# A change to a kernel

A Trainium2 kernel in Tile. Each change is traced through the code before it is run; then its result is given, and at the end why.

## The inputs

From the reference program:

~~~python
D_MODEL = 2048
BATCH = 1
SEQ = 256
DEPTH = 2
DIFF_HEADS = 8
DIFF_HEAD_DIM = 64
DIFF_WIDTH = DIFF_HEADS * 2 * DIFF_HEAD_DIM
PARTIAL_ROPE_DIM = DIFF_HEAD_DIM // 4
MLA_HEADS = 8
MLA_Q_RANK = 512
MLA_KV_RANK = 256
MLA_NOPE_DIM = 128
MLA_ROPE_DIM = 64
MLA_V_DIM = 128
MLA_WIDTH = MLA_HEADS * MLA_V_DIM
IN_SIZES = (DIFF_WIDTH, DIFF_WIDTH, DIFF_WIDTH, MLA_Q_RANK, MLA_KV_RANK, MLA_ROPE_DIM, D_MODEL, D_MODEL)
IN_COLS = 3 * DIFF_WIDTH + MLA_Q_RANK + MLA_KV_RANK + MLA_ROPE_DIM + 2 * D_MODEL
D_FF = -((-8 * D_MODEL) // (3 * 256)) * 256
PLE_DIM = 256
ROPE_THETA = 500000.0
Q_BLOCK = 128
NORM_EPS = 1e-6
SUBLN_EPS = 1e-5
kernel_name = 'hybrid_diffattn_mla_gated_encoder'
_drawn_inputs = setup_inputs
def setup_inputs(seed: int = 0) -> dict:
    key = jax.random.key(seed)
    ks = iter(jax.random.split(key, 32))
    f32 = jnp.float32
    def w(shape, fan_in):
        return jax.random.normal(next(ks), shape, f32) * (fan_in ** -0.5)
    def gain(shape):
        return 1.0 + 0.02 * jax.random.normal(next(ks), shape, f32)
    x = jax.random.normal(next(ks), (BATCH, SEQ, D_MODEL), f32)
    p = jax.random.normal(next(ks), (DEPTH, BATCH, SEQ, PLE_DIM), f32)
    offsets = jax.random.randint(next(ks), (BATCH, 1), 0, SEQ, dtype=jnp.int32)
    positions = jnp.arange(SEQ, dtype=jnp.int32)[None, :] + offsets
    return {
        'x': x,
        'p': p,
        'positions': positions,
        'g_mix': gain((DEPTH, D_MODEL)),
        'w_in': w((DEPTH, D_MODEL, IN_COLS), D_MODEL),
        'lambda_q1': 0.1 * jax.random.normal(next(ks), (DEPTH, DIFF_HEAD_DIM), f32),
        'lambda_k1': 0.1 * jax.random.normal(next(ks), (DEPTH, DIFF_HEAD_DIM), f32),
        'lambda_q2': 0.1 * jax.random.normal(next(ks), (DEPTH, DIFF_HEAD_DIM), f32),
        'lambda_k2': 0.1 * jax.random.normal(next(ks), (DEPTH, DIFF_HEAD_DIM), f32),
        'g_subln': gain((DEPTH, 2 * DIFF_HEAD_DIM)),
        'g_q_latent': gain((DEPTH, MLA_Q_RANK)),
        'w_q_up': w((DEPTH, MLA_Q_RANK, MLA_HEADS * (MLA_NOPE_DIM + MLA_ROPE_DIM)), MLA_Q_RANK),
        'g_kv_latent': gain((DEPTH, MLA_KV_RANK)),
        'w_kv_up': w((DEPTH, MLA_KV_RANK, MLA_HEADS * (MLA_NOPE_DIM + MLA_V_DIM)), MLA_KV_RANK),
        'w_branch_diff': w((DEPTH, DIFF_WIDTH, D_MODEL), DIFF_WIDTH),
        'w_branch_mla': w((DEPTH, MLA_WIDTH, D_MODEL), MLA_WIDTH),
        'w_out': w((DEPTH, D_MODEL, D_MODEL), D_MODEL),
        'g_ffn': gain((DEPTH, D_MODEL)),
        'w_gate_up': w((DEPTH, D_MODEL, 2 * D_FF), D_MODEL),
        'w_down': w((DEPTH, D_FF, D_MODEL), D_FF),
        'w_ple_in': w((DEPTH, PLE_DIM, D_MODEL), PLE_DIM),
        'g_ple': gain((DEPTH, D_MODEL)),
        'w_ple_gate': w((DEPTH, D_MODEL, D_MODEL), D_MODEL),
        'g_final': gain((D_MODEL,)),
    }
def setup_inputs(seed=0):
    import zlib
    import numpy as np
    out = dict(_drawn_inputs(seed))
    spreads = {}
    factors = {'g_mix': 3.196,
     'g_subln': 5.048,
     'g_q_latent': 8.0,
     'g_kv_latent': 8.0,
     'g_ffn': 3.364,
     'g_ple': 153.422,
     'g_final': 23.891}
    for name, (base, spread) in spreads.items():
        noise = np.random.default_rng([zlib.crc32(name.encode()), seed]).standard_normal(out[name].shape)
        drawn = base * np.exp(spread * noise) if base else spread * noise
        out[name] = jnp.asarray(drawn.astype(out[name].dtype))
    for name, factor in factors.items():
        out[name] = (out[name] * factor).astype(out[name].dtype)
    return out
~~~

## The kernel

This version passes the check below. Parts that the changes do not touch are left out, as marked.

~~~python
import itertools
import math
from contextlib import ExitStack
import numpy as np
import concourse.bass as bass
import concourse.tile as tile
from concourse import mybir
from concourse._compat import with_exitstack
from concourse.masks import make_identity
F32 = mybir.dt.float32
F32R = mybir.dt.float32r
I32 = mybir.dt.int32
AF = mybir.ActivationFunctionType
ALU = mybir.AluOpType
AX = mybir.AxisListType
P = 128
T = 256
DM = 2048
NC = DM // P
DEPTH = 2
DH = 8
MH = 8
QR = 512
KVR = 256
DFF = 5632
NF = DFF // P
PLE = 256
THETA = 500000.0
EPS = 1e-6
SUB_EPS = 1e-5
MLA_SCALE = (128 + 64) ** -0.5
FF_PARTS = ((0, 14), (14, 28), (28, 44))
PT = 8
W_BUFS = 4
WARM = 8
BOTH = 14
PAD = 96 - 64 - 8
STEP = 48
GAPS = {("fa", 0): (8, 0), ("fc", 0): (48, 0), ("fa", 7): (0, 16)}
KR_GAP = 56
DIFF_SCALE = 0.125
NARROW_AT = 4
FIRST = 7
LATE = 3
PLACES = {24: ["N0"], 59: ["S0", "N1"], 112: ["S1", "T0"], 124: ["O0"], 148: ["S2", "T1"], 160: ["O1"], 176: ["S3", "T2"], 188: ["O2"], 210: ["S4", "T3"], 222: ["O3"], 234: ["S5", "T4"],
          240: ["O4"], 256: ["R0", "T5"], 268: ["S6", "O5"], 297: ["S7", "T6", "F0"], 337: ["O6", "T7"], 361: ["O7"], 416: ["S8"], 424: ["F4"], 428: ["F5"],
          432: ["F6", "S9"], 438: ["F7", "T8"], 480: ["S10", "T9"], 495: ["O9"]}
NO_SYNC = mybir.DependencyInfo(mybir.DependencyClass.NoSync, mybir.DependencyReason.DATA)
TWO_PI = 2.0 * math.pi
C1 = 6.28125
C2 = float(np.float32(math.floor((TWO_PI - C1) * 2.0**20) / 2.0**20))
C3 = float(np.float32(TWO_PI - C1 - C2))
ROUND = 12582912.0
PI_IN = float(np.nextafter(np.float32(math.pi), np.float32(0)))
@with_exitstack
def encoder(ctx, tc, x, p, positions, cols, lams, wq, wk, wv, wcq, wckv, wkr, wga, wgb,
            w_q_up, w_kn, w_v, w_bd, w_bm, w_out, w_gate, w_up, w_down, w_pin, w_pg, rope_c, out):
    nc = tc.nc
    V, A, PE = nc.vector, nc.scalar, nc.tensor
    PSUM = bass.MemoryType.PSUM
    pool = lambda name, bufs=1, **k: ctx.enter_context(tc.tile_pool(name=name, bufs=bufs, **k))
    const = pool("const")
    wts = pool("wts")
    tmp = pool("tmp")
    stat = pool("stat")
    ps_mm = pool("ps_mm", 4, space=PSUM)
    ps_s = pool("ps_s", 2, space=PSUM)
    ps_at = pool("ps_at", 2, space=PSUM)
    def scratch(tag, bufs, n=T):
        return tmp.tile([P, n], F32, tag=tag, name=tag, bufs=bufs)
    def bank(ps=ps_at, tag="at", name="at", shape=(P, 2 * T)):
        return ps.tile(list(shape), F32, tag=tag, name=name)
    def tt(o, a, b, op):
        return V.tensor_tensor(out=o, in0=a, in1=b, op=op)
    def stt(o, a, s, b, op0, op1):
        return V.scalar_tensor_tensor(out=o, in0=a, scalar=s, in1=b, op0=op0, op1=op1)
    def ts(o, a, s1, s2, op0, op1=ALU.bypass):
        return V.tensor_scalar(out=o, in0=a, scalar1=s1, scalar2=s2, op0=op0, op1=op1)
    ua = [const.tile([P, 2 * T], F32R, name=f"ua{j}") for j in range(NC)]
    ub = [const.tile([P, 2 * T], F32R, name=f"ub{j}") for j in range(NC)]
    def slot(name):
        def at(j, dt=F32):
            before, behind = GAPS.get((name, j), (0, 0))
            t = const.tile([P, before + 2 * T + behind], dt, tag=f"{name}{j}", name=f"{name}{j}")
            return t[:, before : before + 2 * T].rearrange("p (c t) -> p c t", c=2)
        return at
    fa, fb, fc = slot("fa"), slot("fb"), slot("fc")
    def operand(t):
        return t.rearrange("p c t -> p (c t)")
    xT = const.tile([P, NC, T], F32, name="xT")
    gcol = const.tile([P, cols.shape[1] + PAD], F32, name="gcol")[:, : cols.shape[1]]
    rc = const.tile([P, rope_c.shape[1]], F32, name="rc")
    nc.scalar.dma_start(gcol, cols)
    off = {}
    at = 0
    for name, n in COLS:
        off[name] = at
        at += n
    def g(name, i=0):
        return gcol[:, off[name] + i : off[name] + i + 1]
    ident = const.tile([P, P], F32, name="ident")
    make_identity(nc, ident)
    ones_r = const.tile([P, P], F32R, name="ones")
    ones = ones_r.bitcast(F32)
    V.memset(ones, 1.0)
    times = const.tile([P, 6], F32, name="times")
    for k, value in enumerate((4.0 / DM, -4.0 / DM, 4.0 * EPS, -4.0 * EPS, -0.5)):
        nc.gpsimd.memset(times[:, k : k + 1], value)
    halves = rc[:, 4 : 4 + P]
    aside = [fa(j) for j in range(5)]
    posi = aside[0][:, 0, :].bitcast(I32)
    posf = aside[0][:, 1, :]
    got = []
    def tables():
        V.tensor_copy(posf, posi)
        for i, name in enumerate("pm"):
# ... lines 117 to 127 left out
            cs = const.tile([P, T], F32, name="cos_" + name)
            sn = const.tile([P, T], F32, name="sin_" + name)
# ... lines 130 to 134 left out
    neg_lam = const.tile([P, DEPTH], F32, name="neg_lam")
    gsub = const.tile([P, DEPTH], F32, name="gsub")
    lam_s = const.tile([P, DEPTH, 2], F32, name="lam_s")
    lam_in = tmp.tile([P, 2, T], F32, tag="E", name="lam_in", bufs=2).rearrange("p l (f d) -> p l f d", f=4)
    def small_loads():
        for o, i in (
            (rc, rope_c),
            (posi, positions.to_broadcast([P, T])),
            (lam_in, lams.to_broadcast([P, DEPTH * 256]).rearrange("p (l f d) -> p l f d", l=DEPTH, f=4)),
        ):
            tc.keep_in_program_order(nc.sync.dma_start(o, i))
    def lambdas():
        prs = fb(2)
        for i in range(DEPTH):
            lam_init = 0.8 - 0.6 * math.exp(-0.3 * i)
            pr = prs[:, i, :128].rearrange("p (f d) -> p f d", f=2)
            tt(pr, lam_in[:, i, 0:2, :], lam_in[:, i, 2:4, :], ALU.mult)
            V.tensor_reduce(out=lam_s[:, i, :], in_=pr, axis=AX.X, op=ALU.add)
            A.activation(lam_s[:, i, :], lam_s[:, i, :], AF.Exp)
            tt(neg_lam[:, i : i + 1], lam_s[:, i, 1:2], lam_s[:, i, 0:1], ALU.subtract)
            ts(neg_lam[:, i : i + 1], neg_lam[:, i : i + 1], -lam_init, None, ALU.add)
            ts(gsub[:, i : i + 1], g("g_subln", i), 1.0 - lam_init, None, ALU.mult)
    def piece(src, n, high=0, low=0):
        w = wts.tile([P, PT * P], F32, tag="w32", name="w32", bufs=W_BUFS)
        lo = wts.tile([P, PT * P + 64], F32R, tag="wlo", name="wlo", bufs=3)[:, low : low + PT * P]
        if not step:
            step.append(wts.tile([P, STEP], F32, tag="step", name="step", bufs=1))
            nc.gpsimd.memset(step[0], 0.0)
        hi = wts.tile([P, PT * P + 64], F32R, tag="whi", name="whi", bufs=3)[:, high : high + PT * P]
# ... lines 164 to 170 left out
        for k in range(len(srcs)):
            s = slice(k * m, (k + 1) * m)
            last_split[:] = A.activation(hi[:, s], w[:, s], AF.Copy), tt(lo[:, s], w[:, s], hi[:, s].bitcast(F32), ALU.subtract)
        if chores:
            with after_splits():
                chores.pop(0)()
        return hi, lo
    def squared(c):
        for j in range(c // 2, c // 2 + 2):
            sq0.append(fb(j))
            A.activation(sq0[j], xT[:, 2 * j : 2 * j + 2, :], AF.Square)
            if j:
                tt(sq0[0], sq0[0], sq0[j], ALU.add)
    last_split, last_mm, chores, sq0, step, blocks, ordered, recent, late = [], [], [], [], [], [], [], [], []
    narrow_first = []
    def after_splits():
        stack = ExitStack()
        for i in last_split:
            stack.enter_context(tc.issue_after(i.ins))
        return stack
    def emit(acc, hi, lo, at, us, first, last, inside=None):
        for j, u in enumerate(us):
            s, start, stop = slice((at + j) * P, (at + j + 1) * P), first and j == 0, last and j == len(us) - 1
            lead = PE.matmul(acc, hi[:, s], u, start=start, stop=False)
            if inside and inside[0] == j:
                with tc.issue_after(lead.ins):
                    inside[1]()
            rest = PE.matmul(acc[:, T:], lo[:, s], u[:, :T], start=False, stop=stop)
            if blocks:
                behind(lead.ins, blocks[-1][1])
                behind(rest.ins, lead.ins)
            if ordered:
                blocks.append((lead.ins, rest.ins))
            if late and j == LATE:
                pair_, = late
                behind(pair_[0], recent[0][1])
                behind(pair_[1], pair_[0])
                behind(lead.ins, pair_[1])
                late.clear()
            recent[:] = [(lead.ins, rest.ins)]
            if inside and inside[0] == j:
                tc.keep_in_program_order(rest)
    def product(src, us, inside=None, new=False):
        acc = bank(ps_mm, "mm", "mm")
        n = len(us)
        for a in range(0, n, PT):
            m = min(PT, n - a)
            hi, lo = piece(src[:, a * P : (a + m) * P], m)
            emit(acc, hi, lo, 0, us[a : a + m], a == 0, a + m == n, inside and (inside[0] - a, inside[1]))
        if new:
            late[:] = recent
        return acc
    def pair(src, us):
        n = len(us)
        hi, lo = piece(src.rearrange("n p m -> p n m"), 2 * n)
        for j in range(2):
            acc = bank(ps_mm, "mm", "mm")
            emit(acc, hi, lo, j * n, us, True, True)
            yield acc
    def joined(acc, o=None):
        t = scratch("join", 3)
        A.activation(t, acc[:, T:], AF.Copy)
        o = scratch("a", 4) if o is None else o
        tt(o, acc[:, :T], t, ALU.add)
        return o
    def split(u, src, gain=None):
        hi, lo = u[:, :T], u[:, T:]
        if gain is None:
            return A.activation(hi, src, AF.Copy), tt(lo, src, hi.bitcast(F32), ALU.subtract)
        return A.activation(hi, src, AF.Copy, scale=gain), stt(lo, src, gain, hi.bitcast(F32), ALU.mult, ALU.subtract)
    def rsqrt(src, n, eps, width):
        v, y, a = (stat.tile([P, 2 * DH], F32, tag="r" + s, name="r" + s, bufs=2)[:, :width] for s in "vya")
        ts(v, src, 1.0 / n, eps, ALU.mult, ALU.add)
        ts(y.bitcast(I32), v.bitcast(I32), -0.5, 1597463007.0, ALU.mult, ALU.add)
        for _ in range(3):
            stt(a, y, -0.5, y, ALU.mult, ALU.mult)
            tt(a, a, v, ALU.mult)
            stt(y, a, 1.5, y, ALU.add, ALU.mult)
        return y
    def rsqrt_column(src, y, tag):
        c = stat.tile([P, 2], F32, tag="c" + tag, name="c" + tag, bufs=1)
        z = stat.tile([P, 1], F32, tag="z" + tag, name="z" + tag, bufs=1)
        h = stat.tile([P, 1], F32, tag="h" + tag, name="h" + tag, bufs=1)
        yield stt(c, times[:, :2], src, times[:, 2:4], ALU.mult, ALU.add)
        yield nc.gpsimd.tensor_tensor(out=z, in0=c[:, 0:1], in1=times[:, 4:5], op=ALU.pow)
        yield stt(h, z, c[:, 1:2], z, ALU.mult, ALU.mult)
        yield stt(y, h, 3.0, z, ALU.add, ALU.mult)
    def square_into(acc, src, first):
        if first:
            A.activation(acc, src, AF.Square)
        else:
            sq = scratch("sq", 2)
            A.activation(sq, src, AF.Square)
            tt(acc, acc, sq, ALU.add)
    def in_parts(sums):
        u = stat.tile([P, 2 * T], F32R, tag="sums", name="sums", bufs=1)
        split(u, sums)
        return u
    def row_norm(u, together=False):
        s = bank()
        for j in range(2):
            i = PE.matmul(s[:, :T], ones_r, u[:, j * T : (j + 1) * T], start=j == 0, stop=j == 1)
            if together:
                tc.keep_in_program_order(i)
        v, a = (scratch("sh", 2) for _ in range(2))
        y = stat.tile([P, T], F32, tag="row", name="row", bufs=2)
        ts(v, s[:, :T], 1.0 / DM, EPS, ALU.mult, ALU.add)
# ... lines 278 to 283 left out
    def column(row):
        t = scratch("sh", 2)
        c = stat.tile([P, 2], F32, tag="rcol", name="rcol", bufs=1)
        for b in range(2):
            tt(t[:, b * P : (b + 1) * P], row[:, b * P : (b + 1) * P], ident, ALU.mult)
        V.tensor_reduce(out=c, in_=t.rearrange("p (b t) -> p b t", b=2), axis=AX.X, op=ALU.add)
        return c
    def norm(sums, n):
        s = bank()
        for j, a in enumerate(sums):
            for b in range(2):
                PE.matmul(s[:, b : b + 1], a[:, b * P : (b + 1) * P], ones[:, 0:1], start=j + b == 0, stop=j + b == len(sums))
        return rsqrt(s[:, 0:2], n, EPS, 2)
    def spread(col, behind):
        s, group = bank(), []
        for b in range(2):
            i = PE.matmul(s[:, b * P : (b + 1) * P], col[:, b : b + 1].to_broadcast([P, P]), ident, start=b == 0, stop=b == 1)
            group.append(i.ins)
            if behind:
                tc.keep_in_program_order(i)
        groups["N"].append(group)
        row = stat.tile([P, T], F32, tag="row", name="row", bufs=2)
        i = A.activation(row, s[:, :T], AF.Copy)
        if behind:
            with tc.issue_after(i.ins):
                A.activation(stat.tile([P, 2], F32, tag="table", name="table", bufs=1), ones[:, 0:2], AF.Exp)
        return row
    def normed(sums, *products):
        rows, parts = [], in_parts(sums)
        inside = (), (2, lambda: rows.append(row_norm(parts, True))), None
        got = [joined(product(w, us, i, i is inside[0])) for (w, us), i in zip(products, inside)]
        return rows[0], got
    def squares():
        return stat.tile([P, T], F32, tag="ssq", name="ssq", bufs=2)
    def stream(us, gain):
        acc = squares()
        def add(c):
            split(us[c], xT[:, c, :], g(gain, c))
            square_into(acc, xT[:, c, :], c == 0)
        return acc, add
    def accumulate(n, acc):
        tt(xT[:, n, :], xT[:, n, :], acc[:, :T], ALU.add)
        tt(xT[:, n, :], xT[:, n, :], acc[:, T:], ALU.add)
    krs = [const.tile([P, gap + 2 * T], F32R, name=f"kr{j}")[:, gap:] for j, gap in enumerate((KR_GAP, 0))]
    for t in krs:
        nc.gpsimd.memset(t.bitcast(F32), 0.0)
    def halves_of_pair():
        rows = [slice(64 * j, 64 * j + 64) for j in range(2)]
        return [(rows[j], rows[1 - j], slice(j * T, (j + 1) * T)) for j in range(2)]
    def twice(o, a, scale=1.0):
        A.activation(o.rearrange("p (h t) -> p h t", h=2), a.rearrange("p (h t) -> p h t", h=1).to_broadcast([P, 2, T]), AF.Copy, scale=scale)
        return halves_of_pair()
    def stacked(o, a, scale=None):
        for s, other, t in twice(o, a, scale or 1.0):
            if scale is None:
                tt(o[other, t], a[s], o[s, t].bitcast(F32), ALU.subtract)
            else:
                stt(o[other, t], a[s], scale, o[s, t].bitcast(F32), ALU.mult, ALU.subtract)
    def cleared(rest):
        for _, other, t in halves_of_pair():
            nc.gpsimd.memset(rest[other, t].bitcast(F32), 0.0)
    def mirrored(o, rest, a):
        for s, other, t in twice(o, a):
            tt(rest[s, t], a[s], o[s, t].bitcast(F32), ALU.subtract)
            A.activation(o[other, t], o[s, t].bitcast(F32), AF.Copy)
    def rotated(a, c_, s_, o=None):
        if o is None:
            r = bank()[:, :T]
            groups["R"].append([PE.matmul(r, halves, a, start=True, stop=True).ins])
        else:
            r = a
        t = scratch("sh", 2)
        V.stream_shuffle(t, r, SWAP16)
        tt(t, t, s_, ALU.mult)
        tt(a, r, c_, ALU.mult)
        tt(a, a, t, ALU.add)
        if o is None:
            hi, rest = krs
            A.activation(hi[:, :T], a, AF.Copy)
            for j in range(2):
                s, t = slice(64 * j, 64 * j + 64), slice(j * T, (j + 1) * T)
                tt(rest[s, t], a[s], hi[s, :T].bitcast(F32), ALU.subtract)
        else:
            stacked(o, a)
    def narrow(src, us):
        acc = bank(ps_mm, "mm", "mm")
        w = wts.tile([P, PT * P], F32, tag="w32", name="w32", bufs=W_BUFS)
        nc.sync.dma_start(w, src)
        w = w.rearrange("p (c m) -> p c m", m=64)
        for a in range(0, NC, PT):
            both = wts.tile([P, PT * P + 64], F32R, tag="whi", name="whi", bufs=3)[:, : PT * P]
            hi, lo = (both.rearrange("p (c f m) -> p c f m", f=2, m=64)[:, :, f, :] for f in range(2))
            part = w[:, a : a + PT, :]
            A.activation(hi, part, AF.Copy)
            tt(lo, part, hi.bitcast(F32), ALU.subtract)
            for j in range(PT):
                i = PE.matmul(acc, both[:, j * P : (j + 1) * P], us[a + j], start=a + j == 0, stop=a + j == NC - 1)
                if a + j == 0:
                    narrow_first[:] = [i.ins]
        return acc
    def three(q, k):
        return [(q[:, :T], k[:, T:]), (q[:, T:], k[:, :T]), (q[:, :T], k[:, :T])]
    def scores(*maps):
# ... lines 387 to 390 left out
        for j, b in steps_:
            for S, pairs in reversed(list(zip(Ss, maps))):
                q, k = pairs[j]
                one = len(maps) == 1
                start, stop = j == 0 and (one or b == 0), j == len(pairs) - 1 and (one or b == 1)
                group.append(PE.matmul(S[:, b, :], q[:, b * P : (b + 1) * P], k, start=start, stop=stop).ins)
        groups["S"].append(group)
        return Ss
    def exps(S, E, scale=1.0):
        nm, sm, rs = (stat.tile([P, 2], F32, tag=t, name=t, bufs=4) for t in ("nm", "sm", "rsum"))
        V.tensor_reduce(out=nm, in_=S, axis=AX.X, op=ALU.max, negate=True)
        if scale != 1.0:
            ts(nm, nm, scale, None, ALU.mult)
        for b in range(2):
            last_exp[0] = first = A.activation(E[:, b, :], S[:, b, :], AF.Exp, bias=nm[:, b : b + 1], scale=scale, accum_out=sm[:, b : b + 1])
            if not first_exp:
                first_exp.append(first.ins)
        V.reciprocal(out=rs, in_=sm)
        return rs
    def turned(W, parts=False):
        tp, group = bank(shape=(P, 2, T)), []
        for kb in range(2):
            for b in range(2):
                group.append(PE.transpose(tp[:, kb, b * P : (b + 1) * P], W[:, b, kb * P : (kb + 1) * P], ident).ins)
        groups["T"].append(group)
        if len(step) == 1:
            step.append(tmp.tile([P, 16], F32, tag="gap", name="gap", bufs=1))
            nc.gpsimd.memset(step[1], 0.0)
        wt = [tmp.tile([P, 2, T], F32R if parts else F32, tag="wt", name="wt", bufs=4) for _ in range(1 + parts)]
        A.activation(wt[0], tp, AF.Copy)
        if not parts:
            return wt[0]
        tt(wt[1], tp, wt[0].bitcast(F32), ALU.subtract)
        return wt
    def head(vals, kb, h):
        return vals[:, kb, h // 4, (h % 4) * P : (h % 4 + 1) * P]
    def weights(tag="E", dt=F32):
        return tmp.tile([P, 2, T], dt, tag=tag, name=tag, bufs=2)
    groups = {k: [] for k in "NSTOFR"}
    def behind(late, early):
        tc.add_manual_dep(late, early.name, NO_SYNC, reason="order of matmuls")
    def place(block, names):
        lead, rest = blocks[block]
        parts = [lead, *(i for name in names for i in groups[name[0]][int(name[1:])])]
        for early, late in zip(parts, parts[1:]):
            behind(late, early)
        behind(rest, parts[-1])
        behind(blocks[block + 1][0], parts[-1])
    last_exp = [None]
    first_exp = []
    SWAP16 = [(j + 16) % 32 for j in range(32)]
    ROPE16 = [(j + 8) if j < 8 else (j - 8) if j < 16 else j for j in range(32)]
    def first_chunk(into, u, hi, lo):
        for parts in (((hi, 0), (hi, T)), ((lo, 0),)):
            for b in range(2):
                for w, t in parts:
                    tc.keep_in_program_order(PE.matmul(into[b], u[:, t + b * P : t + (b + 1) * P], w, start=w is hi and t == 0, stop=False))
    def values(src, us, load=None):
        vals = stat.tile([P, 2, 2, 512], F32, tag="vals", name="vals", bufs=1)
        n = len(us)
        order = [(half, a, 2) for half in range(2) for a in range(0, n, 2)]
        if load:
            order = [(None, a, 1) for a in range(BOTH)] + [(half, BOTH, n - BOTH) for half in range(2)]
        banks = {}
        for half, a, m in order:
            if a == 0:
                for k in (0, 1) if half is None else (half,):
                    banks[k] = [bank(ps_mm, "mm", "mmv") for _ in range(2)]
            if load and not half:
                load(a, m)
            if half is None:
                hi, lo = piece([src[k][:, a * 512 : (a + 1) * 512] for k in range(2)], 8, 32, 16)
            else:
                hi, lo = piece(src[half][:, a * 512 : (a + m) * 512], 4 * m, 32, 16)
            for j in range(2 if half is None else m):
                k, c = (j, a) if half is None else (half, a + j)
                s = slice(j * 512, (j + 1) * 512)
                if load and c == 0:
                    first_chunk(banks[k], us[0], hi[:, s], lo[:, s])
                    continue
                for b in range(2):
                    xh = us[c][:, b * P : (b + 1) * P]
                    xl = us[c][:, T + b * P : T + (b + 1) * P]
                    PE.matmul(banks[k][b], xh, hi[:, s], start=c == 0, stop=False)
                    PE.matmul(banks[k][b], xl, hi[:, s], start=False, stop=False)
                    last_mm[:] = [PE.matmul(banks[k][b], xh, lo[:, s], start=False, stop=c == n - 1)]
            if half or a + m < n:
                yield
            if a + m == n:
                for b in range(2):
                    A.activation(vals[:, b, half, :], banks[half][b], AF.Copy)
                if not half:
                    yield vals
    A.activation(lam_s[:, 0, :], ones[:, 0:2], AF.Copy)
    warm = bank()
    preset = nc.const_aps.tensor(1.0, [P, P], F32)
    for _ in range(WARM):
        PE.matmul(warm[:, :P], preset, preset, start=True, stop=True)
    def load(c, m):
        tc.keep_in_program_order(nc.sync.dma_start(xT[:, c : c + m, :], x[:, c : c + m, :]))
        for j in range(c, c + m):
            split(ua[j], xT[:, j, :], g("g_mix0", j))
        if c == 0:
            tc.keep_in_program_order(V.memset(xT[:, 2, 0:1], 0.0))
    making, chunk = tables(), [0]
    for L in range(DEPTH):
        steps = values(wv[L], ua, None if L else load)
        for vd in steps:
            if L == 0:
                at = chunk[0]
                chunk[0] += 1
                if at == 3:
                    small_loads()
                if at < BOTH:
                    with after_splits():
                        if at % 4 == 3:
                            squared(at - 3)
                        elif at > 4:
                            next(making, None)
                    continue
                with after_splits():
                    squared(NC - 4)
                    tt(sq0[0][:, 0, :], sq0[0][:, 0, :], sq0[0][:, 1, :], ALU.add)
                    parts_ = in_parts(sq0[0][:, 0, :])
                    next(steps)
                    R = row_norm(parts_)
                    rcol = column(R)
                    for _ in making:
                        pass
                    lambdas()
                cos_p, sin_p, cos_m, sin_m = got
                break
            if L:
                parts_ = in_parts(acc)
                next(steps)
                R = row_norm(parts_)
                next(steps)
                rcol = column(R)
                break
        for v in steps:
            vd = vd if v is None else v
        for b in range(2):
            ts(vd[:, b], vd[:, b], rcol[:, b : b + 1], None, ALU.mult)
        cr, sr, crm, srm = (t[:, j, :] for t in (fc(0), fc(1)) for j in range(2))
        for o, t in ((cr, cos_p), (sr, sin_p), (crm, cos_m), (srm, sin_m)):
            tt(o, t, R, ALU.mult)
        qk = [(operand(fa(h, F32R)), ub[NC - 2 + h % 2], ub[h]) for h in range(DH)]
        for _, _, rest in qk:
            cleared(rest)
        def queries_keys(h, *inside):
            for which, w in enumerate((wq, wk)):
                a = joined(product(w[L, h], ua, inside=inside[which] if inside else None))
                if h == 2 and not which:
                    behind(first_exp[0], last_split[0].ins)
                sh = scratch("sh", 2)
                V.stream_shuffle(sh, a, ROPE16)
                tt(sh, sh, sr, ALU.mult)
                tt(a, a, cr, ALU.mult)
                tt(a, a, sh, ALU.add)
                if which:
                    mirrored(*qk[h][1:], a)
                else:
                    stacked(qk[h][0], a, DIFF_SCALE)
        cq, ckv = ub[8:12], ub[12:14]
        qn, kn, qr = [], [], ub[14:]
        def latent(us, w, raws):
            ss = squares()
            for c in range(len(us)):
                tt(raws[c], joined(product(w[L, c], ua)), R, ALU.mult)
                square_into(ss, raws[c], c == 0)
            return ss
        def latent_norm(us, gain, raws, col, behind=False):
            rl = spread(col, behind)
            for c in range(len(us)):
                stt(raws[c], raws[c], g(f"{gain}{L}", c), rl, ALU.mult, ALU.mult)
                split(us[c], raws[c])
        def keys_up(n):
            for acc in pair(w_kn[L, n : n + 2], ckv):
                kn.append(operand(fb(len(kn), F32R)))
                split(kn[-1], joined(acc))
        def queries_up(n):
            for acc in pair(w_q_up[L, n : n + 2], cq):
                if n < MH:
                    qn.append(operand(fa(len(qn), F32R)))
                    split(qn[-1], joined(acc))
                else:
                    if n > MH:
                        qr.append(operand(fc(len(qr) - 2, F32R)))
                    at = qr[len(qr) - 1] if n > MH else qr[ropes[0]]
                    rotated(joined(acc), cos_m, sin_m, at)
                    ropes[0] += 1
        ropes = [0]
        raws = [t[:, m, :] for t in (fb(5), fb(6), fb(7)) for m in range(2)]
        rq, rkv = raws[:4], raws[4:]
        skv = latent(ckv, wckv, rkv)
        sq = latent(cq, wcq, rq)
        lcols = []
        def norm_and_latent(sq):
            lcols.append(norm([sq], QR))
            latent_norm(ckv, "g_kv_latent", rkv, lcols[0], True)
        first_exp.clear()
        ordered.append(L)
        for group in groups.values():
            group.clear()
        queries_keys(0, (8, lambda: lcols.append(norm([skv], KVR))), (8, lambda: norm_and_latent(sq)))
        queries_keys(1, None, (11, lambda: latent_norm(cq, "g_q_latent", rq, lcols[1])))
        def beside():
            for h in range(2, DH):
                if h < 6:
                    keys_up(2 * h - 4)
                elif h == 7:
                    rotated(joined(narrow(wkr[L], ua)), crm, srm)
                yield
                queries_keys(h)
                yield
            for n in (0, 8, 2, 10):
                if n == 8:
                    settle(0)
                gate(wga, gate_a, next(todo))
                queries_up(n)
                yield
            settle(4)
            for n in (4, 6):
                gate(wga, gate_a, next(todo))
                queries_up(n)
            gate(wga, gate_a, next(todo))
        def gate(w, store, n):
            tt(store(n), joined(product(w[L, n], ua)), R, ALU.mult)
        def gate_a(n):
            if n < FIRST:
                return gate_tile(n)
            if n % 2 == 0 or n == FIRST:
                gas.append(fa(n // 2))
            return gas[-1][:, n % 2, :]
        def gate_tile(n):
            if n == len(early):
                early.append(scratch("sq", 2) if n < 2 else scratch("sig", 2) if n < 4 else stat.tile([P, T], F32, tag=f"early{n}", name=f"early{n}", bufs=1))
            return early[n]
        def gate_b(n):
            if n % 2 == 0:
                gbs.append(fb(n // 2))
            return gbs[n // 2][:, n % 2, :]
        gas, gbs, early = [], [], []
        todo = iter(range(2 * NC))
        def fill_gate():
            n = next(todo)
            gate(*((wga, gate_a, n) if n < NC else (wgb, gate_b, n - NC)))
        def sigmoid(sg):
            si = A.activation(sg, sg, AF.Sigmoid)
            tc.add_manual_dep(si.ins, last_exp[0].ins.name, NO_SYNC, reason="one change of tables")
        fill = beside()
        od, ods = [], ub[:8]
        ssd = stat.tile([P, 2 * DH], F32, tag="ssd", name="ssd", bufs=1)
        def diff_weights(h):
            q, k, rest = qk[h]
            E = [weights(), weights("E1")]
            cuts = [slice(c * T, (c + 1) * T) for c in range(2)]
            r = [exps(S, e) for S, e in zip(scores(*([(q[:, t], k[:, t]), (q[:, t], rest[:, t])] for t in cuts)), E)]
            ts(r[1], r[1], neg_lam[:, L : L + 1], None, ALU.mult)
            for b in range(2):
                A.activation(E[0][:, b, :], E[0][:, b, :], AF.Copy, scale=r[0][:, b : b + 1])
                stt(E[0][:, b, :], E[1][:, b, :], r[1][:, b : b + 1], E[0][:, b, :], ALU.mult, ALU.add)
            return E[0]
        def diff_out(h, W):
            wt = turned(W)
            yield
            o, group = bank(), []
            for b in range(2):
                for kb in range(2):
                    group.append(PE.matmul(o[:, b * P : (b + 1) * P], wt[:, kb, b * P : (b + 1) * P], head(vd, kb, h), start=kb == 0, stop=kb == 1).ins)
            groups["O"].append(group)
            f = fa(h)
            od.append(f[:, 0, :])
            A.activation(od[h], o[:, :T], AF.Copy)
            for b in range(2):
                A.activation(f[:, 1, :P], od[h][:, b * P : (b + 1) * P], AF.Square, accum_out=ssd[:, 2 * h + b : 2 * h + b + 1])
        def settle(h0):
            rd = rsqrt(ssd[:, 2 * h0 : 2 * h0 + 8], P, SUB_EPS, 8)
            for h in range(h0, h0 + 4):
                t, group = bank(), []
                for b in range(2):
                    o, j = od[h][:, b * P : (b + 1) * P], 2 * (h - h0) + b
                    A.activation(o, o, AF.Copy, scale=rd[:, j : j + 1])
                    group.append(PE.transpose(t[:, b * P : (b + 1) * P], o, ident).ins)
                groups["F"].append(group)
                split(ods[h], t[:, :T], gsub[:, L : L + 1])
        def pipelined(weigh, put, heads, step):
            W = weigh(0)
            for h in range(heads):
                step()
                nxt = weigh(h + 1) if h + 1 < heads else None
                out = put(h, W)
                next(out)
                step()
                next(out, None)
                W = nxt
        pipelined(diff_weights, diff_out, DH, lambda: next(fill, None))
        for _ in fill:
            pass
        vm, = (v for v in values(w_v[L], ckv) if v is not None)
        oms = ub[8:]
        def mla_weights(h):
            E = weights()
            t = slice(h % 2 * T, (h % 2 + 1) * T)
            S, = scores(three(qn[h], kn[h]) + [(qr[h // 2][:, t], krs[1][:, t]), (qr[h // 2][:, t], krs[0][:, :T])])
            r = exps(S, E, MLA_SCALE)
            for b in range(2):
                ts(E[:, b, :], E[:, b, :], r[:, b : b + 1], None, ALU.mult)
            return E
        def mla_out(h, W):
            v = head(vm, slice(None), h)
            vs = weights("E1", F32R)
            vh, vl = vs[:, :, :P], vs[:, :, P:]
            A.activation(vh, v, AF.Copy)
            tt(vl, v, vh.bitcast(F32), ALU.subtract)
            wh, wl = turned(W, True)
            yield
            o, group = bank(), []
            for kb in range(2):
                for j, (a, b) in enumerate(((vh, wh), (vh, wl), (vl, wh))):
                    group.append(PE.matmul(o[:, :T], a[:, kb, :], b[:, kb, :], start=kb + j == 0, stop=kb + j == 3).ins)
            groups["O"].append(group)
            split(oms[h], o[:, :T])
        pipelined(mla_weights, mla_out, MH, fill_gate)
        for block, names in PLACES.items():
            place(block, names)
        behind(narrow_first[0], groups["T"][NARROW_AT][-1])
        ordered.clear()
        blocks.clear()
        for n in todo:
            gate(wgb, gate_b, n - NC)
        ms, merged = ua, []
        for n in range(NC):
            ga = early[n] if n < FIRST else gas[n // 2 - FIRST // 2][:, n % 2, :]
            gb = gbs[n // 2][:, n % 2, :]
            with ExitStack() as stack:
                if n > 1:
                    stack.enter_context(tc.issue_after(merged[n - 2].ins))
                sigmoid(ga)
                sigmoid(gb)
            yd = joined(product(w_bd[L, n], ods))
            tt(yd, yd, ga, ALU.mult)
            ym = joined(product(w_bm[L, n], oms, new=n == 0))
            tt(ym, ym, gb, ALU.mult)
            tt(yd, yd, ym, ALU.add)
            merged.append(split(ms[n], yd)[0])
        acc, add = stream(ub, f"g_ffn{L}")
        for n in range(NC):
# ... lines 739 to 741 left out
        pT, es = ua[14:], []
        raw = fb(0)
        nc.scalar.dma_start(raw, p[L])
        for c in range(2):
            split(pT[c], raw[:, c, :])
        for part, (f0, f1) in enumerate(FF_PARTS):
            for f in range(f0, f1):
                a = pre.pop(0) if pre else joined(product(w_gate[L, f], ub))
                tt(a, a, R, ALU.mult)
                s = scratch("sig", 2)
                A.activation(s, a, AF.Sigmoid)
                tt(a, a, s, ALU.mult)
# ... lines 754 to 770 left out
        if final:
            acc = squares()
            def add(n):
                square_into(acc, xT[:, n, :], n == 0)
                A.activation(xT[:, n, :], xT[:, n, :], AF.Copy, scale=g("g_final", n))
        else:
            acc, add = stream(ua, f"g_mix{L + 1}")
        for n in range(NC - 2 * final):
            a = pre.pop(0) if pre else joined(product(w_pg[L, n], ub))
            tt(a, a, R, ALU.mult)
            s = scratch("sig", 2)
            A.activation(s, a, AF.Sigmoid)
            tt(s, s, es[n // 2][:, n % 2, :], ALU.mult)
            tt(xT[:, n, :], xT[:, n, :], s, ALU.add)
            add(n)
    def halves_of(t):
        return t.rearrange("p (h t) -> p h t", h=2)
# ... lines 788 to 790 left out
    def matmul(*args, **kw):
        return tc.keep_in_program_order(PE.matmul(*args, **kw))
    for n in ends:
        parts[n] = [piece(w_pg[L, n][:, a * P : (a + PT) * P], PT) for a in (0, PT)]
        m = banks[n, 0] = bank(ps_mm, "mm", "mm")
        for j, u in enumerate(ub):
            w, (hi, lo) = slice(j % PT * P, (j % PT + 1) * P), parts[n][j // PT]
            if j < whole[n]:
                matmul(m, hi[:, w], u, start=j == 0, stop=False)
            else:
                matmul(halves_of(m)[:, :, :P], hi[:, w], halves_of(u)[:, :, :P], start=False, stop=False)
            matmul(m[:, T:], lo[:, w], u[:, :T], start=False, stop=j == NC - 1)
    for n in ends:
        m = banks[n, 1] = bank(ps_mm, "mm", "mm")
        for j in range(whole[n], NC):
            w = slice(j % PT * P, (j % PT + 1) * P)
            matmul(halves_of(m[:, :T]), parts[n][j // PT][0][:, w], halves_of(ub[j])[:, :, P:], start=j == whole[n], stop=j == NC - 1)
        tiles_[n] = [scratch(tag, bufs) for tag, bufs in (("join", 3), ("a", 4), ("sig", 2))]
    gains = []
    sqs = [scratch("sq", 2) for _ in range(2)]
    cols_ = [stat.tile([P, 1], F32, tag=f"fin{b}", name=f"fin{b}", bufs=1) for b in range(2)]
    def features(n, b):
# ... lines 813 to 816 left out
        if b == 0:
            A.activation(rest if first else rest[:, :P], m[:, T:] if first else m[:, T : 3 * P], AF.Copy)
            if first:
                yield tt(rest, m[:, :T], rest, ALU.add)
# ... lines 821 to 832 left out
        if b == 0 and not first:
            with tc.issue_after(sigmoid_.ins):
                A.activation(rest[:, P:], m[:, 3 * P :], AF.Copy)
        yield tt(s, s, es[n // 2][:, n % 2, t], ALU.mult)
        x_ = xT[:, n, t]
        i = tt(x_, x_, s, ALU.add)
        A.activation(sqs[b][:, n % 2 * P : (n % 2 + 1) * P], x_, AF.Square)
        gains.append(A.activation(x_, x_, AF.Copy, scale=g("g_final", n)))
        yield i
    def transposed(b, q, into, c0=0, c1=4):
        for c in range(c0, c1):
            tc.keep_in_program_order(PE.transpose(into[:, c * P : (c + 1) * P], xT[:, 4 * q + c, b * P : (b + 1) * P], ident))
        return into
    def factors(b):
        s = bank()
        for j, a in enumerate((acc[:, b * P : (b + 1) * P], sqs[b][:, :P], sqs[b][:, P:])):
            matmul(s[:, 0:1], a, ones[:, 0:1], start=j == 0, stop=j == 2)
        return rsqrt_column(s[:, 0:1], cols_[b], f"fin{b}")
    def scaled(o, src, col, engine):
        if engine is A:
            return A.activation(o, src, AF.Copy, scale=col)
        return ts(o, src, col, None, ALU.mult)
    def rows():
        return wts.tile([P, PT * P], F32, tag="w32", name="w32", bufs=W_BUFS)
    def store(b, q, o):
        tc.keep_in_program_order(nc.sync.dma_start(out[b, :, q * 2 * T : (q + 2) * 2 * T], o))
    def S_bank():
        return operand(bank(ps_s, "S", "S", (P, 2, T)))
    def mm_bank():
        return bank(ps_mm, "mm", "mm")
    def steps(which, n):
        for _ in range(n):
            tc.keep_in_program_order(next(which))
    for _ in features(NC - 2, 0):
        pass
# ... lines 868 to 879 left out
    left, right = slice(0, 2 * T), slice(2 * T, 4 * T)
    with tc.issue_after(gains[-1].ins):
        for j in range(2):
            scaled(parts_[j][:, left], t0[2 * j], cols_[0], A)
# ... lines 884 to 892 left out
COLS = [("g_mix0", 16), ("g_mix1", 16), ("g_ffn0", 16), ("g_ffn1", 16), ("g_ple0", 16), ("g_ple1", 16), ("g_final", 16),
        ("g_q_latent0", 4), ("g_q_latent1", 4), ("g_kv_latent0", 2), ("g_kv_latent1", 2), ("g_subln", 2)]
LATENT_ORDER = [q // 32 * 16 + q % 16 + q % 32 // 16 * 32 for q in range(64)]
# ... lines 896 to 909 left out
def tiles(w):
    d, k, n = w.shape
    w = w.reshape(d, k // P, P, n // P, P).transpose(0, 3, 2, 1, 4)
    return np.ascontiguousarray(w).reshape(d, n // P, P, k)
def wide(w):
    d, k, n = w.shape
    w = w.reshape(d, k // P, P, n // 512, 512).transpose(0, 3, 2, 1, 4)
    return np.ascontiguousarray(w).reshape(d, n // 512, P, k // P * 512)
def columns(v):
    return v.reshape(-1, P).T
def laid_out(a):
# ... lines 921 to 925 left out
    kv = a["w_kv_up"].reshape(DEPTH, KVR, MH, 256)
    flat = lambda w: w.reshape(w.shape[0], w.shape[1], -1)
    named = {f"{n}{i}": a[n][i] for n in ("g_mix", "g_ffn", "g_ple", "g_q_latent", "g_kv_latent") for i in range(DEPTH)}
    named["g_final"] = a["g_final"]
    named["g_subln"] = a["g_subln"]
    return {
# ... lines 932 to 934 left out
        "cols": np.ascontiguousarray(np.concatenate([columns(named[n]) for n, _ in COLS], axis=1)),
        "lams": np.ascontiguousarray(np.stack([a["lambda_q1"], a["lambda_q2"], a["lambda_k1"], a["lambda_k2"]], axis=1).reshape(1, -1)),
        "wq": tiles(z[0]), "wk": tiles(z[1]), "wv": wide(z[2]), "wcq": tiles(z[3]), "wckv": tiles(z[4]),
        "wkr": np.ascontiguousarray(z[5][:, :, LATENT_ORDER].reshape(DEPTH, NC, P, 64).transpose(0, 2, 1, 3)).reshape(DEPTH, P, NC * 64), "wga": tiles(z[6]), "wgb": tiles(z[7]),
        "w_q_up": tiles(np.concatenate([flat(up[..., :128]), flat(up[..., 128:][..., LATENT_ORDER])], axis=2)),
        "w_kn": tiles(flat(kv[..., :128])), "w_v": wide(flat(kv[..., 128:])),
# ... lines 941 to 945 left out
def kernel(**inputs):
    import concourse.bacc as bacc
    from concourse.bass_utils import run_bass_kernel_spmd
    nc = bacc.Bacc("TRN2", target_bir_lowering=False, num_devices=1, dynamic_dma_scratch_size=8192)
    arrays, args = {}, []
    for name, a in laid_out(inputs).items():
        arrays[f"in_{name}"] = a
        args.append(nc.dram_tensor(f"in_{name}", a.shape, mybir.dt.from_np(a.dtype), kind="ExternalInput").ap())
    args.append(nc.dram_tensor("out_y", (2, P, DM), F32, kind="ExternalOutput").ap())
    with tile.TileContext(nc, schedule_with_timeline_sim=True) as tc:
        encoder(tc, *args)
    r = run_bass_kernel_spmd(nc, [arrays], core_ids=[0])
# ... lines 958 to 960 left out
~~~

## The check

Each version is built for the chip and then run in the instruction-level simulator with its race detector on. The run must end, and the outputs must be finite and agree with the reference within bounds. A version can fail by a data race, a semaphore race, a deadlock, NaN or inf, wrong values, a read of memory that it has not written, or a refusal by the build. The simulator fills memory that was never written with NaN and refuses most reads of bytes that still belong to an earlier tile. Tile gives a tile its slot at its first write; tiles of one tag take their slots in the order in which the code first writes them, while other ready work may be reordered; a deadlock over slots is found when the kernel is built. The race detector takes semaphore waits and drains, with what follows from them, as order. Queue order serves between TensorE's matmuls and transposes, except in the row-tile case below; on another engine it does not order a compute instruction's write after an earlier compute instruction's read, whatever the distance. It also counts as data races, when nothing orders them, two engines on one PSUM bank and 32-partition quadrant, reads included; two matmuls from different row tiles of one tiling mode into one bank and quadrant; and two Pool instructions in which different Q7 cores both read or both write the same 16 partitions, the cores being counted from each operand's start partition. A wait on an engine's compute instruction covers its earlier compute instructions. Most reads of SBUF or PSUM bytes last written under another tensor's name are refused, padding included.

## Change 1, to the kernel above

~~~diff
--- before.py
+++ after.py
@@ -42,8 +42,8 @@
 NARROW_AT = 4
 FIRST = 7
 LATE = 3
-PLACES = {24: ["N0"], 59: ["S0", "N1"], 112: ["S1", "T0"], 124: ["O0"], 148: ["S2", "T1"], 160: ["O1"], 176: ["S3", "T2"], 188: ["O2"], 210: ["S4", "T3"], 222: ["O3"], 234: ["S5", "T4"],
-          240: ["O4"], 256: ["R0", "T5"], 268: ["S6", "O5"], 297: ["S7", "T6", "F0"], 337: ["O6", "T7"], 361: ["O7"], 416: ["S8"], 424: ["F4"], 428: ["F5"],
+PLACES = {24: ["N0"], 59: ["S0", "N1"], 112: ["S1", "T0"], 124: ["O0"], 148: ["S2", "T1"], 160: ["O1"], 180: ["S3", "T2"], 192: ["O2"], 210: ["S4", "T3"], 222: ["O3"], 234: ["S5", "T4"],
+          240: ["O4"], 256: ["R0", "T5"], 268: ["S6", "O5"], 302: ["S7", "T6", "F0"], 337: ["O6", "T7"], 361: ["O7"], 416: ["S8"], 424: ["F4"], 428: ["F5"],
           432: ["F6", "S9"], 438: ["F7", "T8"], 480: ["S10", "T9"], 495: ["O9"]}
 NO_SYNC = mybir.DependencyInfo(mybir.DependencyClass.NoSync, mybir.DependencyReason.DATA)
 TWO_PI = 2.0 * math.pi
@@ -560,7 +560,8 @@
                 square_into(ss, raws[c], c == 0)
             return ss
         def latent_norm(us, gain, raws, col, behind=False):
-            rl = spread(col, behind)
+            normalized(us, gain, raws, spread(col, behind))
+        def normalized(us, gain, raws, rl):
             for c in range(len(us)):
                 stt(raws[c], raws[c], g(f"{gain}{L}", c), rl, ALU.mult, ALU.mult)
                 split(us[c], raws[c])
@@ -580,11 +581,11 @@
                     rotated(joined(acc), cos_m, sin_m, at)
                     ropes[0] += 1
         ropes = [0]
-        raws = [t[:, m, :] for t in (fb(5), fb(6), fb(7)) for m in range(2)]
-        rq, rkv = raws[:4], raws[4:]
+        rkv = [fb(7)[:, m, :] for m in range(2)]
+        rq = [t[:, T:].bitcast(F32) for t in cq]
         skv = latent(ckv, wckv, rkv)
         sq = latent(cq, wcq, rq)
-        lcols = []
+        lcols, lrows = [], []
         def norm_and_latent(sq):
             lcols.append(norm([sq], QR))
             latent_norm(ckv, "g_kv_latent", rkv, lcols[0], True)
@@ -593,7 +594,7 @@
         for group in groups.values():
             group.clear()
         queries_keys(0, (8, lambda: lcols.append(norm([skv], KVR))), (8, lambda: norm_and_latent(sq)))
-        queries_keys(1, None, (11, lambda: latent_norm(cq, "g_q_latent", rq, lcols[1])))
+        queries_keys(1, None, (11, lambda: lrows.append(spread(lcols[1], False))))
         def beside():
             for h in range(2, DH):
                 if h < 6:
@@ -603,11 +604,14 @@
                 yield
                 queries_keys(h)
                 yield
+            normalized(cq, "g_q_latent", rq, lrows[0])
             for n in (0, 8, 2, 10):
                 if n == 8:
-                    settle(0)
+                    settle(0, pieces)
                 gate(wga, gate_a, next(todo))
+                pieces = [last_split[0].ins]
                 queries_up(n)
+                pieces.append(last_split[0].ins)
                 yield
             settle(4)
             for n in (4, 6):
@@ -664,13 +668,16 @@
             A.activation(od[h], o[:, :T], AF.Copy)
             for b in range(2):
                 A.activation(f[:, 1, :P], od[h][:, b * P : (b + 1) * P], AF.Square, accum_out=ssd[:, 2 * h + b : 2 * h + b + 1])
-        def settle(h0):
+        def settle(h0, pieces=()):
             rd = rsqrt(ssd[:, 2 * h0 : 2 * h0 + 8], P, SUB_EPS, 8)
             for h in range(h0, h0 + 4):
                 t, group = bank(), []
                 for b in range(2):
                     o, j = od[h][:, b * P : (b + 1) * P], 2 * (h - h0) + b
-                    A.activation(o, o, AF.Copy, scale=rd[:, j : j + 1])
+                    with ExitStack() as stack:
+                        if pieces:
+                            stack.enter_context(tc.issue_after(pieces[(h - h0) // 2]))
+                        A.activation(o, o, AF.Copy, scale=rd[:, j : j + 1])
                     group.append(PE.transpose(t[:, b * P : (b + 1) * P], o, ident).ins)
                 groups["F"].append(group)
                 split(ods[h], t[:, :T], gsub[:, L : L + 1])
~~~

### Trace

**Step 1. The hunks in order.**
- `PLACES`: S3/T2 go from block 176 to 180, O2 from 188 to 192, and S7/T6/F0 from 297 to 302. Only PE order edges are touched.
- `latent_norm` is divided into `spread` (bank "at", stat tag "row") and `normalized` (`raws`, `us`).
- `rkv` becomes `[fb(7)[:, m, :] for m in range(2)]` (tag fb7). `rq` becomes the low halves of `cq`, i.e. `ub[8..11][:, T:]` bitcast to F32. Tags fb5 and fb6 lose a user, and `lrows` is new.
- `queries_keys(1, ...)`: the inside call now only makes the spread row, [128, 256] in tag "row".
- `beside`: `normalized(cq, ...)` now runs just before the loop over `(0, 8, 2, 10)`. `pieces` collects two ACT instructions.
- `settle` takes `pieces` and orders its ACT scaling by `issue_after`.

**Step 2. PLACES, counted by hand.** `ordered` is filled before `queries_keys(0)`. Each `product` over `ua` gives 16 blocks, so heads 0 and 1 fill 0..63. For head 2, `keys_up` gives 4 blocks (64..67) and the queries and keys give 68..99. Head 3 has 100..103 and 104..135. Head 4 has 136..139 and 140..171. Head 5 has 172..175 and 176..207. Head 6 has 208..239. Head 7 has 240..271, since `narrow` adds none.

Then come the n=0 gate at 272..287 and `queries_up(0)` at 288..295. The n=8 gate takes 296..311 and `queries_up(8)` takes 312..319.

Does S3 at 180 have its operands? `qk[3]` is complete from block 135, so yes. S7 at 302 needs `qk[7]`, whose products end at 271. F0 at 302 needs `od[0]` from O0 at 124. `settle(0)` is emitted before block 296 and its first transposes, F0, are placed at 302, while their ACT scaling waits for the split of the gate at 272..287. No backward edge shows here. How `scores` orders its `steps_` is left out and plays no part in this.

**Step 3. `pieces` and `issue_after`.** `settle(0, pieces)` runs at n=8, and `pieces` was bound at n=0 with two entries: `last_split[0].ins` after the gate, and again after `queries_up(0)`. For h=0..3, `(h - h0) // 2` is 0, 0, 1, 1, so it stays inside the list. `last_split[0]` is the `A.activation` in `piece`, so the edge is on ACT and points to an instruction traced earlier. `settle(4)` passes `()`, whose truth value is false, and skips the block. Closed by `pieces.append(last_split[0].ins)`.

**Step 4. `rq` inside `cq`.** `cq = ub[8:12]`. Does anything else use ub 8..11 in between? `qk` uses `ub[14]`, `ub[15]` and `ub[0..7]`, and `ckv` is `ub[12:14]`. `qr` starts as `ub[14:]`, and `oms = ub[8:]` is written only after `queries_up`. So the raw values stay alone in those halves until `normalized`.

In `split(us[c], raws[c])`, ACT writes `u[:, :T]` from `u[:, T:]`. Then `tt(lo, src, hi..., subtract)` has lo and src at exactly the same addresses. That is an elementwise fp32 subtract in place with no shift, and `tensor_tensor` has no 2-port mode, so the half-splitting hazard with partly overlapping operands does not arise. ACT's read of src comes before the DVE overwrite, because the DVE op also reads ACT's `hi`. The low half ends as the F32R residue before any matmul reads it. The bitcast is between two 4-byte dtypes. Closed.

**Step 5. The row held longer.** Tag "row" has bufs=2. R holds one slot until the gates end. The ckv row takes the other and is released after `latent_norm(ckv)`. The cq row then takes that slot and holds it until `normalized(cq, ...)`. Does another "row" tile get its first write in between? `beside` makes none up to that call, and the next is a later `row_norm`. `normalized` precedes every `queries_up`, so `cq` is ready at block 288. Closed by the placement of `normalized(cq, "g_q_latent", rq, lrows[0])` ahead of the loop. `lrows[0]` is appended in `queries_keys(1)`, before `fill` is first stepped.

**Step 6. `rkv` and the call `fb(7)`.** The old line was `[t[:, m, :] for t in (fb(5), fb(6), fb(7)) for m in range(2)]`. There each `fb` call ran once and both m slices came from that one tile. The new line is `[fb(7)[:, m, :] for m in range(2)]`, where the element expression is evaluated on each trip.

- m=0: `at(7)` runs `const.tile(..., tag="fb7")`, giving tile X, and `rkv[0]` is X's columns 0..255.
- m=1: `at(7)` runs `const.tile(..., tag="fb7")` again, giving tile Y, and `rkv[1]` is Y's columns 256..511.

Is there room for both? `const = pool("const")` has bufs=1 and `slot` passes no `bufs`, so tag fb7 has one slot. `gate_b` keeps its tile in `gbs` and slices that; nothing is kept here.

**Step 7. Do X and Y need the slot at the same time?** `latent(ckv, wckv, rkv)`, with `len(us)` = 2:
- c=0: `tt(raws[0], joined(...), R, ALU.mult)` is the first write to X, and X takes the slot. `square_into(ss, raws[0], True)` reads it.
- c=1: `tt(raws[1], ...)` is the first write to Y. Y needs X released.

X's later accessors are in `normalized(ckv, ..., rkv, spread(lcols[0], True))` at c=0: `stt(raws[0], raws[0], ..., rl, ...)` and then `split(us[0], raws[0])`. X's release depends on all of them.

On what does `rl` depend? `spread(lcols[0])` reads `lcols[0] = norm([skv], KVR)`. That reads `skv = ss`, which is complete only after `square_into(ss, raws[1], False)`, and that reads Y.

The cycle is: Y's first write waits for X's release; X's release waits for `stt(raws[0])`; that waits for `rl`, for `norm([skv])`, for the square of Y, and so for Y's first write. Reordering ready work cannot break it, since every link is a data or slot dependency. It already arises for L=0.

**Step 8. Could Y share X's bytes quietly?** The two slices cover disjoint columns, so by bytes they would not overlap. The slot, however, goes to a tile as a whole at its first write, and X is still live. So it is neither an overwrite nor a stale read.

**Step 9. Remaining users.** `kn[5]` and `kn[6]` take fb5 and fb6 with fewer predecessors. `kn[7]` in `keys_up(6)` would also queue behind Y. This adds no separate fault. PSUM banks keep their tags. The SBUF total does not grow with the printed lines: `rq` moves into tiles that already exist.

**Step 10. Weighing.** The new order edges, the in-place split and the longer-lived row all close. The double call of `fb(7)` against a tag with one slot makes a circular wait on every schedule, before any value is computed. Nothing else found comes ahead of it. The forecast is a deadlock over slot fb7, reported when the kernel is built.

Verdict before the run: it deadlocks (chance of passing: 3 in 100).

### Result

The version deadlocked.

~~~text
DeadlockException: Deadlock detected!
Tile fb7_664 (needed by I-766, InstTensorTensor from kernel.py::74) is waiting for a slot of tag 'fb7' (without tag= or offset=, a tile's tag is its name) of pool 'const' (bufs=1); all of that tag's slots are held by fb7_663.
Tile whi_1147 (needed by I-1149, InstActivation from kernel.py::173) is waiting for a slot of tag 'whi' (without tag= or offset=, a tile's tag is its name) of pool 'wts' (bufs=3); all of that tag's slots are held by whi_1006, whi_1058, whi_1080.
Tile w32_1297 (needed by I-1300, InstDMACopy from kernel.py::170) is waiting for a slot of tag 'w32' (without tag= or offset=, a tile's tag is its name) of pool 'wts' (bufs=4); all of that tag's slots are held by w32_1145, w32_1167, w32_1202, w32_1224.
If the tiles on a line above must be live at the same time, raise bufs= for their tag or give some of them another tag.
  line 962, in kernel: with tile.TileContext(nc, schedule_with_timeline_sim=True) as tc:
~~~

## Trying a fix

Steps 6 and 7 found it: fb7_663 is the first tile of `rkv`, and fb7_664 is the second, first written by `tt` in I-766. The whi and w32 lines are likely the weight queue stalled behind them. One `fb(7)` call must supply both halves.

~~~diff
--- before.py
+++ after.py
@@ -582,5 +582,5 @@
                     ropes[0] += 1
         ropes = [0]
-        rkv = [fb(7)[:, m, :] for m in range(2)]
+        rkv = [t[:, m, :] for t in (fb(7),) for m in range(2)]
         rq = [t[:, T:].bitcast(F32) for t in cq]
         skv = latent(ckv, wckv, rkv)
~~~

Both slices now come from one fb7 tile, so the second write needs no new slot, and `kn[7]` takes the slot after the ckv normalization. No space is added. What the deadlock hid is the moved placements, the cq row held until `normalized`, and the in-place split in `cq`. By the printed lines, F0 at block 302 waits only for splits of earlier pieces, and tag row needs two slots. Left-out lines keep a small risk. Chance of passing: 88 in 100.

The patched version was refused by the build.

~~~text
DOES NOT COMPILE: [INTERNAL_ERROR] [NCC_INLA001] Unhandled exception with message: === BIR verification failed ===
Reason: Instruction output is consumed by FP32r matmult I-2505 but is not rounded to FP32r
Instruction: I-819
Opcode: TensorTensor
Instruction Source: (TensorTensor: I-819)Source Kernel "kernel:"File "kernel.py",line 74
Output index: 0
Argument AP:
Access Pattern: [[512,128],[1,256]]
Offset: 256
Memory Location: {ub8_100}@SB<0,57472>(128x2048)#Internal DebugInfo: <ub8_100||[128, 512]>
[cut]
~~~

### A second try, on top of the first

The slot deadlock is gone, and a fault that it hid now shows. I-819, a TensorTensor from line 74, writes columns 256 to 511 of ub8_100. That is `tt(raws[c], ...)` in `latent` on `rq[0]`, whose `t[:, T:].bitcast(F32)` makes the output plain F32. I-2505, likely a `queries_up` matmul, reads `cq` as F32R. The verifier does not credit the later in-place rewrite by `split`, so step 4 closed the bitcast too early. All four `rq` slices share the slip. A repair needs four F32 rows outside tiles of F32R operands, live until `normalized`. Tags fb5 and fb6 are needed earlier by `kn`. Rounding the raw values would change them. The two sig slots, early4 and early5 have the right shape, and their gates n=2 to 5 come after `normalized`.

~~~diff
--- before.py
+++ after.py
@@ -583,5 +583,6 @@
         ropes = [0]
         rkv = [t[:, m, :] for t in (fb(7),) for m in range(2)]
-        rq = [t[:, T:].bitcast(F32) for t in cq]
+        rq = [scratch("sig", 2) for _ in range(2)]
+        rq += [stat.tile([P, T], F32, tag=f"early{n}", name=f"early{n}", bufs=1) for n in (4, 5)]
         skv = latent(ckv, wckv, rkv)
         sq = latent(cq, wcq, rq)
~~~

The raw values now go to F32 tiles that no matmul reads, and only `split` writes `cq`, with F32R outputs. Each of the four tiles ends in `normalized`, traced before `gate_tile` reuses its slot, so no wait should close a circle. The tags, sizes and slot counts already exist, so no space is added. The remaining risk is a left-out user of these tags, or a PE order edge in `PLACES` that has not yet been simulated. Chance of passing: 87 in 100.

The patched version passed the check.

The pass confirms both repairs together in the simulator; the patched version was not run on a chip. It cures the deadlock, and it removes the write that the build refused, whose values were not wrong by the printed lines. It gives up parking `rq` in `cq`: sig, early4 and early5 are held until `normalized`. No run tested the moved placements alone. The first try's "waits only for splits of earlier pieces" is false: F0's scaling also reads `od` and `rd`, and `place` puts F0 behind T6.

## Why change 1 failed

By the statement of the check, a tile takes a slot of its tag as a whole at its first write. Two tiles of a tag with one slot therefore cannot both be live, even if they use disjoint columns. The older comprehension was safe because `for t in (fb(5), fb(6), fb(7))` made each tile once and cut both slices from it. The repair allocates once in the same way.

The first try uncovered a second rule, which comes from the build's message: the output of a TensorTensor that an FP32r matmul consumes must be rounded to FP32r. The raw values written through `t[:, T:].bitcast(F32)` were plain F32 in a tile that matmuls read. `split` rewrote those bytes as F32R before the product, and the build refused the earlier write all the same, so this is an objection of the checker to the write and no sign of wrong values. Before the change, the raw values lay in the F32 slices of `fb(5)` and `fb(6)`, and only `split` carried them into `cq`.

On a chip. The build stops while the instructions are being ordered, so no program exists and nothing reaches a chip.

The trace in hindsight. The forecast of a deadlock was right, and steps 6 and 7, which decide it, hold. The block counts of step 2 recount the same: 272..287 for the n=0 gate, 296..311 for the n=8 gate.

Step 4 argued for the order and the addresses of the in-place `split`, then called the bitcast closed because both dtypes have 4 bytes. The first try's refusal shows that this was not enough: the build also asks how an F32R operand's bytes were rounded when written. Step 10 repeated that closure, and the deadlock hid the second fault.

The patched version ran with the row of step 5 held until `normalized` and with the moved `PLACES`, and passed. Since it moves `rq` out of `cq`, the in-place `split` of step 4 was never simulated.

To carry over. When a list comprehension over slices of a tile is rewritten, check whether the allocating call now sits inside the repeated expression; a tag with fewer slots than the tiles of it that must be live together deadlocks the build, here two tiles on bufs=1. When plain F32 values are parked in a tile that F32R matmuls read, check how every write to it is rounded, even one that is overwritten before the matmul.
